# A change to a kernel

A Trainium2 kernel in Tile for eight cores. Each change is traced through the code before it is run; then its result is given, and at the end why.

## The inputs

From the reference program:

~~~python
D_MODEL = 1024
BATCH = 1
SEQ = 1024
DEPTH = 2
N_MIXERS = 2
N_S5_LAYERS = (DEPTH + 1) // 2
N_ATTN_LAYERS = DEPTH // 2
N_META = 16
GRID_W = 64
HEAD_DIM = 64
N_Q_HEADS = D_MODEL // HEAD_DIM
N_KV_HEADS = N_Q_HEADS // 4
Q_PER_KV = N_Q_HEADS // N_KV_HEADS
QKV_WIDTH = (N_Q_HEADS + 2 * N_KV_HEADS) * HEAD_DIM
QUERY_BLOCK = 128
ROPE_THETA = 10000.0
ROPE_AXIS_DIM = HEAD_DIM // 2
QK_EPS = 1e-6
S5_GROUP_CH = 16
S5_GROUPS = D_MODEL // S5_GROUP_CH
S5_STATE = 64
S5_DT_MIN = 1e-3
S5_DT_MAX = 1e-1
D_FF = -(-8 * D_MODEL // (3 * 256)) * 256
LN_EPS = 1e-5
DEEPNORM_ALPHA = (2.0 * DEPTH) ** 0.25
DEEPNORM_BETA = (8.0 * DEPTH) ** -0.25
kernel_name = "hybrid_s5_gqa_deepnorm_encoder"
~~~

The reference program's inputs, by name, type and shape, before any split over the cores:

~~~text
x: bfloat16 [1, 1024, 1024]
meta_tokens: bfloat16 [16, 1024]
s5_lambda_re: bfloat16 [1, 2, 64, 64]
s5_lambda_im: bfloat16 [1, 2, 64, 64]
s5_log_dt: bfloat16 [1, 2, 64]
s5_b_re: bfloat16 [1, 2, 64, 64, 16]
s5_b_im: bfloat16 [1, 2, 64, 64, 16]
s5_c_re: bfloat16 [1, 2, 64, 16, 64]
s5_c_im: bfloat16 [1, 2, 64, 16, 64]
s5_d: bfloat16 [1, 1024]
s5_w_glu: bfloat16 [1, 1024, 1024]
s5_w_out: bfloat16 [1, 1024, 1024]
attn_w_qkv: bfloat16 [1, 1024, 1536]
attn_q_gain: bfloat16 [1, 64]
attn_k_gain: bfloat16 [1, 64]
attn_w_out: bfloat16 [1, 1024, 1024]
ffn_w_gate: bfloat16 [2, 1024, 2816]
ffn_w_up: bfloat16 [2, 1024, 2816]
ffn_w_down: bfloat16 [2, 2816, 1024]
ln_gain: bfloat16 [2, 2, 1024]
ln_bias: bfloat16 [2, 2, 1024]
~~~

## The kernel

This version passes the check below.

~~~python
import contextlib
import math
import numpy as np
import concourse.bass as bass
import concourse.tile as tile
from concourse import mybir
F32 = mybir.dt.float32
I32 = mybir.dt.int32
BF = mybir.dt.bfloat16
FP = mybir.dt.float16
AF = mybir.ActivationFunctionType
ALU = mybir.AluOpType
AX = mybir.AxisListType
ENG = mybir.EngineType
LNEXP = "natural_log_exp_and_others"
ALL8 = ("core_a", "core_b", "hbm")
GROUPS = [list(range(8))]
D = 1024
NT = 144
ALPHA = float((2.0 * 2) ** 0.25)
MAGIC = 12582912.0
TWO_PI = 6.283185
LN_EPS = 1e-5
QK_EPS = 1e-6
NCH = 130
def input_shard_spec():
    return {
        "s5_lambda_re": (None, None, ALL8, None),
        "s5_lambda_im": (None, None, ALL8, None),
        "s5_log_dt": (None, None, ALL8),
        "s5_b_re": (None, None, ALL8, None, None),
        "s5_b_im": (None, None, ALL8, None, None),
        "s5_c_re": (None, None, ALL8, None, None),
        "s5_c_im": (None, None, ALL8, None, None),
        "s5_d": (None, ALL8),
    }
def _rope_table():
    rows = np.repeat(np.arange(16), 64).astype(np.float32)
    cols = np.tile(np.arange(64), 16).astype(np.float32)
    inv = (10000.0 ** (-np.arange(0, 32, 2, dtype=np.float32) / np.float32(32))).astype(np.float32)
    ar, ac = rows[:, None] * inv[None], cols[:, None] * inv[None]
    cos = np.concatenate([np.cos(ar), np.cos(ar), np.cos(ac), np.cos(ac)], 1)
    sin = np.concatenate([-np.sin(ar), np.sin(ar), -np.sin(ac), np.sin(ac)], 1)
    return np.concatenate([cos, sin], 1).astype(np.float32)
def _const_table():
    fwd_b, bwd_b = 7 - np.arange(8), np.arange(8)
    fwd_c, bwd_c = np.arange(9), 8 - np.arange(9)
    kk = np.stack([np.concatenate([fwd_b, fwd_c]), np.concatenate([bwd_b, bwd_c])])
    kk = np.repeat(kk[:, None, :], 4, 1).reshape(-1)
    row = np.concatenate([kk, np.arange(NCH)]).astype(np.float32)
    return np.concatenate([np.eye(128, dtype=np.float32), np.tile(row[None], (128, 1))], 1)
class K:
    pass
def kernel(tc, ins, outs):
    nc = tc.nc
    S = K()
    S.tc, S.nc, S.ins = tc, nc, ins
    consts = nc.inline_tensor(_const_table(), name="consts_tab")
    rope = nc.inline_tensor(_rope_table(), name="rope_tab")
    with (
        tc.sbuf_pool(name="wp", bufs=18) as wp,
        tc.sbuf_pool(name="cp", bufs=1) as cp,
        tc.manual_schedule(engines={ENG.Pool, ENG.Activation, ENG.DVE, ENG.PE, ENG.SP}),
        contextlib.ExitStack() as stack,
    ):
        S.wp, S.cp = wp, cp
        S.npp = 0
        def open_ps():
            S.npp += 1
            S.pst = contextlib.ExitStack()
            S.pp = S.pst.enter_context(tc.psum_pool(name="pp%d" % S.npp, bufs=8))
        def close_ps():
            S.pst.close()
        def ps(shape, dt=F32):
            return S.pp.tile(shape, dt, tag="ps", name="ps")
        S.ps, S.open_ps, S.close_ps = ps, open_ps, close_ps
        open_ps()
        stack.callback(close_ps)
        cst = cp.tile([128, 128 + 8 * 17 + NCH], F32, name="cst")
        s5 = K()
        s5.lam = cp.tile([8, 3, 128], BF, name="lam")
        s5.ldt = cp.tile([8, 2], BF, name="ldt")
        nc.scalar.dma_start(out=cst[:], in_=consts[:, :])
        nc.sync.dma_start(out=s5.lam[:, 1, :], in_=ins["s5_lambda_im"][0].rearrange("d (gp g2) n -> (d gp) (g2 n)", g2=2))
        nc.scalar.dma_start(out=s5.ldt[:], in_=ins["s5_log_dt"][0].rearrange("d (gp g2) -> (d gp) g2", g2=2))
        nc.scalar.dma_start(out=s5.lam[:, 0, :], in_=ins["s5_lambda_re"][0].rearrange("d (gp g2) n -> (d gp) (g2 n)", g2=2))
        nc.scalar.preload_act_table_set("exp_and_others")
        pid = nc.sync.partition_id()
        load_s5(S, s5, pid)
        xrow = cp.tile([128, D], BF, name="xrow")
        nc.sync.dma_start(out=xrow[:], in_=ins["x"][0, bass.ds(pid * 128, 128), :])
        mrow = cp.tile([16, D], BF, name="mrow")
        nc.sync.dma_start(out=mrow[:], in_=ins["meta_tokens"][:, :])
        csr = cp.tile([128, 128], F32, name="csr")
        nc.sync.dma_start(out=csr[:], in_=rope[bass.ds(pid * 128, 128), :])
        lnr = cp.tile([64, 128], BF, name="lnr")
        nc.sync.dma_start(out=lnr[0:32, :], in_=ins["ln_gain"][:, :, :].rearrange("i j (n p) -> (i j n) p", p=128))
        nc.sync.dma_start(out=lnr[32:64, :], in_=ins["ln_bias"][:, :, :].rearrange("i j (n p) -> (i j n) p", p=128))
        qkg = cp.tile([128, 2, 64], BF, name="qkg")
        nc.sync.dma_start(out=qkg[:, 0, :], in_=ins["attn_q_gain"][0, :].partition_broadcast(128))
        nc.sync.dma_start(out=qkg[:, 1, :], in_=ins["attn_k_gain"][0, :].partition_broadcast(128))
        S.idf = cst[:, 0:128]
        idb = cp.tile([128, 128], BF, name="idb")
        idh = cp.tile([128, 128], FP, name="idh")
        def make_ident():
            nc.vector.tensor_copy(idb[:], S.idf)
            nc.vector.tensor_copy(idh[:], S.idf)
        S.make_ident = make_ident
        ones = cp.tile([128, 128], BF, name="ones")
        nc.gpsimd.memset(ones[:], 1.0 / D)
        cb = cp.tile([128, 4], F32, name="cb")
        nc.gpsimd.memset(cb[:, 0:1], math.pi / 2)
        nc.gpsimd.memset(cb[:, 1:2], LN_EPS)
        nc.gpsimd.memset(cb[:, 2:3], QK_EPS)
        S.cb, S.idb, S.idh, S.ones, S.cst = cb, idb, idh, ones, cst
        W = weight_stream(S)
        w_glu = [W.cols(ins["s5_w_glu"][0], 256 * i, 256) for i in range(4)]
        w_so = [W.cols(ins["s5_w_out"][0], 256 * i, 256) for i in range(4)]
        wg0, wu0 = [], []
        for i in range(11):
            wg0.append(W.cols(ins["ffn_w_gate"][0], 256 * i, 256))
            wu0.append(W.cols(ins["ffn_w_up"][0], 256 * i, 256))
        gT = s5_mixer(S, s5)
        S.lnp = cp.tile([128, 64], F32, name="lnp")
        p = ps([128, 64], BF)
        nc.tensor.transpose(p[:], lnr[:], idb[0:64, 0:64])
        nc.vector.tensor_copy(S.lnp[:], p[:])
        xT = cp.tile([128, 8, NT], F32, name="xT")
        for hf in range(2):
            p = ps([128, 4, 128], BF)
            for n in range(4):
                k = hf * 4 + n
                nc.tensor.transpose(p[:, n, :], xrow[:, k * 128:(k + 1) * 128], idb[:])
            nc.scalar.activation(xT[:, hf * 4:hf * 4 + 4, 0:128], p[:], AF.Copy, scale=ALPHA)
        p = ps([128, 8, 16], BF)
        for k in range(8):
            nc.tensor.transpose(p[:, k, :], mrow[:, k * 128:(k + 1) * 128], idb[0:16, 0:16])
        nc.scalar.activation(xT[:, :, 128:NT], p[:], AF.Copy, scale=ALPHA)
        r3 = cp.tile([128, D], F32, name="r3")
        st3 = cp.tile([128, 2, 6], F32, name="st3")
        with (
            tc.sbuf_pool(name="fmp", bufs=1) as fm,
            tc.sbuf_pool(name="atp", bufs=1) as ap,
        ):
            S.cp = fm
            def at(shape, dt, name, bufs=1):
                return ap.tile(shape, dt, name=name, tag=name, bufs=bufs)
            att = attn_setup(S, csr, qkg, at)
            z = fm.tile([128, 8, NT], BF, name="z")
            for b in range(3):
                ns = list(range(b * 3, min(8, b * 3 + 3)))
                p = ps([128, 3, NT])
                for i, n in enumerate(ns):
                    for k in range(8):
                        nc.tensor.matmul(p[:, i, :], w_glu[n // 2][:, k, (n % 2) * 128:(n % 2) * 128 + 128], gT[:, k, :], start=(k == 0), stop=(k == 7))
                th = fm.tile([128, 3, NT], FP, name="th", bufs=2)
                nc.scalar.activation(th[:, 0:len(ns)], p[:, 0:len(ns)], AF.Tanh, scale=0.5)
                nc.vector.scalar_tensor_tensor(z[:, ns[0]:ns[-1] + 1], th[:, 0:len(ns)], 1.0, gT[:, ns[0]:ns[-1] + 1], ALU.add, ALU.mult)
            nc.scalar.preload_act_table_set(LNEXP)
            def evict1(r, p, sl):
                nc.vector.scalar_tensor_tensor(r, p, 0.5, xT[:, sl], ALU.mult, ALU.add)
            h1 = proj_ln(S, lambda n, k: w_so[n // 2][:, k, (n % 2) * 128:(n % 2) * 128 + 128], z, 8, evict1, 0)
            nc.scalar.preload_act_table_set("silu_and_others")
            wd0 = [W.rows(ins["ffn_w_down"][0], 256 * i, 2) for i in range(11)]
            hid = ffn_up(S, h1, wg0, wu0, NT)
            nc.scalar.preload_act_table_set(LNEXP)
            w_kv = [W.part(ins["attn_w_qkv"][0], 512 * i, 4, 1024, 512) for i in range(2)]
            w_q = [[W.part(ins["attn_w_qkv"][0], 512 * i, 4, 512 * j, 512) for i in range(2)] for j in range(2)]
            def evict2(r, p, sl):
                nc.vector.scalar_tensor_tensor(r, h1[:, sl], ALPHA, p, ALU.mult, ALU.add)
            h2 = proj_ln(S, lambda n, k: wd0[k // 2][:, k % 2, n * 128:(n + 1) * 128], hid, 22, evict2, 1)
            wg1, wu1, w_ao = [], [], []
            def later_weights():
                w_ao.extend(W.rows(ins["attn_w_out"][0], 256 * i, 2) for i in range(4))
                for i in range(11):
                    wg1.append(W.cols(ins["ffn_w_gate"][1], 256 * i, 256))
                    wu1.append(W.cols(ins["ffn_w_up"][1], 256 * i, 256))
            attention(S, att, at, r3, st3, h2, w_kv, w_q, w_ao, later_weights)
            wd1 = [W.rows(ins["ffn_w_down"][1], 256 * i, 2) for i in range(11)]
        with tc.sbuf_pool(name="fin", bufs=1) as fn:
            S.cp = fn
            g3 = fn.tile([128, 4, D], BF, name="g3")
            for i, (nm, l) in enumerate((("ln_gain", 0), ("ln_bias", 0), ("ln_gain", 1), ("ln_bias", 1))):
                nc.scalar.dma_start(out=g3[:, i, :], in_=ins[nm][1, l, :].partition_broadcast(128))
            h3 = fn.tile([128, D], FP, name="h3")
            mv, rs = ln_scale(S, st3)
            h3f = fn.tile([128, 8, 128], FP, name="h3f")
            for hf in range(2):
                hs = slice(hf * 512, hf * 512 + 512)
                nc.vector.tensor_scalar(h3[:, hs], r3[:, hs], mv[:, 0:1], rs[:], ALU.subtract, ALU.mult)
                nc.vector.tensor_tensor(h3[:, hs], h3[:, hs], g3[:, 0, hs], ALU.mult)
                nc.vector.tensor_tensor(h3[:, hs], h3[:, hs], g3[:, 1, hs], ALU.add)
                p = ps([128, 4, 128], FP)
                for n in range(4):
                    k = hf * 4 + n
                    nc.tensor.transpose(p[:, n, :], h3[:, k * 128:(k + 1) * 128], idh[:])
                nc.scalar.copy(h3f[:, hf * 4:hf * 4 + 4, :], p[:])
            nc.scalar.preload_act_table_set("silu_and_others")
            hid1 = ffn_up(S, h3f, wg1, wu1, 128)
            nc.scalar.preload_act_table_set(LNEXP)
            r4 = fn.tile([128, D], F32, name="r4")
            st4 = fn.tile([128, 2, 6], F32, name="st4")
            for hf in range(2):
                p = ps([128, 512])
                for k in range(22):
                    nc.tensor.matmul(p[:], hid1[:, k, :], wd1[k // 2][:, k % 2, hf * 512:(hf + 1) * 512], start=(k == 0), stop=(k == 21))
                nc.vector.scalar_tensor_tensor(r4[:, hf * 512:(hf + 1) * 512], h3[:, hf * 512:(hf + 1) * 512], ALPHA, p[:], ALU.mult, ALU.add)
                nc.vector.bn_stats(st4[:, hf, :], r4[:, hf * 512:(hf + 1) * 512])
            mv, rs = ln_scale(S, st4)
            xo = fn.tile([128, D], FP, name="xo")
            ob = fn.tile([128, 4, 256], BF, name="ob")
            oall = fn.tile([128, 4, 8, 256], BF, name="oall")
            with tc.collective(replica_groups=GROUPS, shared_outs=[oall[:]], sems=4) as cc:
                incs = []
                for q in range(4):
                    qs = slice(q * 256, q * 256 + 256)
                    nc.vector.tensor_scalar(xo[:, qs], r4[:, qs], mv[:, 0:1], rs[:], ALU.subtract, ALU.mult)
                    nc.vector.tensor_tensor(xo[:, qs], xo[:, qs], g3[:, 2, qs], ALU.mult)
                    nc.vector.tensor_tensor(ob[:, q], xo[:, qs], g3[:, 3, qs], ALU.add)
                    incs.append(cc.remote_dma_broadcast_einops(oall[:, q], ob[:, q], remote_sem=cc.sems[q], repeat="R p f -> S p R f"))
                for q in range(4):
                    cc.wait_inc(cc.sems[q], incs[q], acquire=[oall[:, q]])
            for q in range(4):
                nc.sync.dma_start(out=outs[0][0, :, q * 256:(q + 1) * 256].rearrange("(r p) f -> p r f", r=8), in_=oall[:, q])
def weight_stream(S):
    nc, wp = S.nc, S.wp
    class Stream:
        def new(self):
            return wp.tile([128, 2048], BF, tag="w", name="w")
        def cols(self, w, c0, n):
            t = self.new()[:].rearrange("p (k c) -> p k c", k=8)
            nc.sync.dma_start(out=t, in_=w[:, c0:c0 + n].rearrange("(k p) c -> p k c", p=128))
            return t
        def rows(self, w, r0, nk):
            t = self.new()[:].rearrange("p (k c) -> p k c", k=nk)
            nc.sync.dma_start(out=t, in_=w[r0:r0 + 128 * nk, :].rearrange("(k p) c -> p k c", p=128))
            return t
        def part(self, w, r0, nk, c0, n):
            t = self.new()[:].rearrange("p (k c) -> p k c", k=nk)
            nc.sync.dma_start(out=t, in_=w[r0:r0 + 128 * nk, c0:c0 + n].rearrange("(k p) c -> p k c", p=128))
            return t
    return Stream()
def load_s5(S, s, pid):
    nc, ins, cp = S.nc, S.ins, S.cp
    s.xc = cp.tile([128, 8, 128], BF, name="xc")
    nc.sync.dma_start(out=s.xc[:], in_=ins["x"][0, :, bass.ds(pid * 128, 128)].rearrange("(j t) c -> j t c", t=8))
    s.xm = cp.tile([2, 8, 128], BF, name="xm")
    nc.sync.dma_start(out=s.xm[:], in_=ins["meta_tokens"][:, bass.ds(pid * 128, 128)].rearrange("(j t) c -> j t c", t=8))
    s.b = cp.tile([128, 2, 8, 16], BF, name="bload")
    for i, nm in enumerate(("s5_b_re", "s5_b_im")):
        nc.scalar.dma_start(out=s.b[:, i, :, :], in_=ins[nm][0].rearrange("d (gp g2) n c -> (g2 n) (d gp) c", g2=2))
    s.c = cp.tile([128, 2, 2, 2, 64], BF, name="cload")
    for i, nm in enumerate(("s5_c_re", "s5_c_im")):
        for dup in range(2):
            nc.sync.dma_start(out=s.c[:, i, :, dup, :], in_=ins[nm][0].rearrange("d g c n -> (g c) d n"))
    s.d = cp.tile([8, 16], BF, name="dload")
    nc.scalar.dma_start(out=s.d[:], in_=ins["s5_d"][0].rearrange("(g c) -> g c", c=16))
    return s
def s5_mixer(S, s):
    nc, tc, cp, ps = S.nc, S.tc, S.cp, S.ps
    V, A, G, T = nc.vector, nc.scalar, nc.gpsimd, nc.tensor
    gT = cp.tile([128, 8, NT], BF, name="gT")
    gs = cp.tile([128, 8, NT], BF, name="gs")
    gmeta = cp.tile([128, 2, 8], BF, name="gmeta")
    with tc.sbuf_pool(name="s5p", bufs=1) as sp:
        def t(shape, dt, name, tag=None, bufs=1):
            return sp.tile(shape, dt, name=name, tag=tag or name, bufs=bufs)
        tt, ts = V.tensor_tensor, V.tensor_scalar
        bp = t([128, 2, 8, 136], BF, "bp")
        cw = t([128, 2, 8, 2, 16, 9], BF, "cw")
        tp = t([128, 4, 2, 8, 2, 16], BF, "toep")
        pst = [t([128, 8, 132], BF, "pst%d" % i) for i in range(4)]
        cwv = cw[:].rearrange("p r q g c k -> p (r q) (g c k)")
        G.memset(cwv[0:64, :, 144:288], 0.0)
        G.memset(cwv[64:128, :, 0:144], 0.0)
        V.memset(bp[:], 0.0)
        V.memset(tp[:].rearrange("p a b c d e -> p (a b c d e)"), 0.0)
        for o in pst:
            V.memset(o[:, 0:4, 0:2], 0.0)
            V.memset(o[:, 4:8, 131:132], 0.0)
        S.make_ident()
        V.tensor_copy(s.lam[:, 2, :].rearrange("p (a n) -> p a n", a=2), s.ldt[:].unsqueeze(2).to_broadcast([8, 2, 64]))
        p = ps([128, 3, 8], BF)
        for i in (2, 0, 1):
            T.transpose(p[:, i, :], s.lam[:, i, :], S.idb[0:8, 0:8])
        lr, li, dt = (t([128, 8], F32, n) for n in ("lr", "li", "dt"))
        A.activation(dt[:], p[:, 2, :], AF.Exp)
        V.tensor_copy(lr[:], p[:, 0, :])
        V.tensor_copy(li[:], p[:, 1, :])
        ea, f1, r1 = (t([128, 8], F32, n) for n in ("ea", "f1", "r1"))
        tt(ea[:], lr[:], dt[:], ALU.mult)
        V.scalar_tensor_tensor(f1[:], li[:], 1.0 / (2 * math.pi), dt[:], ALU.mult, ALU.mult)
        kk = S.cst[:, 128:128 + 136].rearrange("p (q k) -> p q k", k=17)
        jj = S.cst[:, 264:264 + NCH]
        def bc(a, n):
            return a.unsqueeze(2).to_broadcast([128, 8, n])
        ke = t([128, 8, 17], F32, "ke")
        tt(ke[:], bc(ea[:], 17), kk, ALU.mult)
        mag = t([128, 8, 17], F32, "mag")
        m8 = t([128, 8], F32, "m8")
        A.activation(m8[:], ea[:], AF.Exp, scale=8.0)
        A.activation(mag[:], ke[:], AF.Exp)
        A.preload_act_table_set("trig_and_small")
        ts(r1[:], f1[:], MAGIC, MAGIC, ALU.add, ALU.subtract)
        tt(f1[:], f1[:], r1[:], ALU.subtract)
        def frac_steps(base, mult, shape, name):
            ang, rr = (t(shape, F32, name + x) for x in "ab")
            yield ang, rr
            eng = G if name == "jt" else V
            eng.tensor_tensor(ang[:], base, mult, ALU.mult)
            ts(rr[:], ang[:], MAGIC, MAGIC, ALU.add, ALU.subtract)
            yield
            eng.tensor_tensor(ang[:], ang[:], rr[:], ALU.subtract)
            ts(rr[:].bitcast(I32), ang[:].bitcast(I32), 0x7FFFFFFF, None, ALU.bitwise_and)
            yield
        fs = frac_steps(bc(f1[:], 17), kk, [128, 8, 17], "pt")
        pf, pa = next(fs)
        next(fs)
        next(fs)
        psn, pcs = t([128, 8, 17], F32, "psn"), t([128, 8, 17], F32, "pcs")
        A.activation(psn[:], pf[:], AF.Sin, scale=TWO_PI)
        A.activation(pcs[:], pa[:], AF.Sin, scale=-TWO_PI, bias=S.cb[:, 0:1])
        f8, r8 = t([128, 8], F32, "f8"), t([128, 8], F32, "r8")
        ts(f8[:], f1[:], 8.0, None, ALU.mult)
        den, tmp = t([128, 8], F32, "den"), t([128, 8], F32, "tmp")
        tt(den[:], lr[:], lr[:], ALU.mult)
        ts(r8[:], f8[:], MAGIC, MAGIC, ALU.add, ALU.subtract)
        tt(tmp[:], li[:], li[:], ALU.mult)
        tt(f8[:], f8[:], r8[:], ALU.subtract)
        tt(den[:], den[:], tmp[:], ALU.add)
        js = frac_steps(bc(f8[:], NCH), jj.unsqueeze(1).to_broadcast([128, 8, NCH]), [128, 8, NCH], "jt")
        jf, ja = next(js)
        u = t([128, 8, NCH], BF, "u")
        xg = t([128, 8, 16, 8], BF, "xg")
        xmg = t([2, 8, 16, 8], BF, "xmg")
        A.copy(xmg[:], s.xm[:].rearrange("j s (g c) -> j g c s", c=16))
        bx = t([128, 2, 8, 16, 8], BF, "bx")
        for i in range(2):
            G.tensor_copy(bx[:, i].rearrange("p q c s -> p (q c) s"), s.b[:, i].rearrange("p q c -> p (q c)").unsqueeze(2).to_broadcast([128, 128, 8]))
        dx = t([8, 16, 8], BF, "dx")
        V.tensor_copy(dx[:], s.d[:].unsqueeze(2).to_broadcast([8, 16, 8]))
        V.tensor_copy(xg[:], s.xc[:].rearrange("j s (g c) -> j g c s", c=16))
        V.reciprocal(den[:], den[:])
        pre, pim = t([128, 8, 17], F32, "pre"), t([128, 8, 17], F32, "pim")
        tt(pre[:], pcs[:], mag[:], ALU.mult)
        tt(pim[:], psn[:], mag[:], ALU.mult)
        tt(lr[:], lr[:], den[:], ALU.mult)
        tt(li[:], li[:], den[:], ALU.mult)
        nr, ni = t([128, 8], F32, "nr"), t([128, 8], F32, "ni")
        for q0, k in ((0, 6), (4, 1)):
            ts(nr[:, q0:q0 + 4], pre[:, q0:q0 + 4, k], -1.0, None, ALU.add)
            V.tensor_copy(ni[:, q0:q0 + 4], pim[:, q0:q0 + 4, k])
        cr, ci = t([128, 8], F32, "cr"), t([128, 8], F32, "ci")
        m1, m2 = t([128, 8], F32, "m1"), t([128, 8], F32, "m2")
        tt(cr[:], nr[:], lr[:], ALU.mult)
        tt(m1[:], ni[:], li[:], ALU.mult)
        tt(ci[:], ni[:], lr[:], ALU.mult)
        tt(m2[:], nr[:], li[:], ALU.mult)
        tt(cr[:], cr[:], m1[:], ALU.add)
        tt(ci[:], ci[:], m2[:], ALU.subtract)
        next(js)
        ba = t([128, 2, 8, 8], BF, "ba")
        bt = t([128, 4, 8, 8], F32, "bt")
        crb, cib = bc(cr[:], 8), bc(ci[:], 8)
        tt(bt[:, 0], pre[:, :, 0:8], crb, ALU.mult)
        tt(bt[:, 1], pim[:, :, 0:8], cib, ALU.mult)
        tt(bt[:, 2], pim[:, :, 0:8], crb, ALU.mult)
        tt(bt[:, 3], pre[:, :, 0:8], cib, ALU.mult)
        tt(ba[:, 0], bt[:, 0], bt[:, 1], ALU.subtract)
        tt(ba[:, 1], bt[:, 2], bt[:, 3], ALU.add)
        prb, pib = t([128, 8, 9], BF, "prb"), t([128, 8, 9], BF, "pib")
        V.tensor_copy(prb[:], pre[:, :, 8:17])
        V.tensor_copy(pib[:], pim[:, :, 8:17])
        p = ps([128, 8], BF)
        T.transpose(p[:], dx[:].rearrange("p a b -> p (a b)"), S.idb[0:8, 0:8])
        dcol = t([128, 8], F32, "dcol")
        A.copy(dcol[:], p[:])
        dd = t([128, 8, 128], BF, "dd")
        for q in range(2):
            p = ps([128, 4, NCH], BF)
            for i in range(4):
                g = q * 4 + i
                T.transpose(p[:, i, 0:2], xmg[:, g].rearrange("j c s -> j (c s)"), S.idb[0:2, 0:2])
                T.transpose(p[:, i, 2:NCH], xg[:, g].rearrange("j c s -> j (c s)"), S.idb[:])
            A.copy(u[:, q * 4:q * 4 + 4, :], p[:])
        csb = t([128, 2, 8, 16], BF, "csb")
        for i in range(2):
            p = ps([128, 2, 128], BF)
            for d in range(2):
                T.transpose(p[:, d, :], s.c[:, i, d].rearrange("p a b -> p (a b)"), S.idb[:])
            pv = p[:].rearrange("p d (gp g2 c) -> p d gp g2 c", g2=2, c=16)
            for g2 in range(2):
                A.activation(csb[g2 * 64:g2 * 64 + 64, i].rearrange("p (d gp) c -> p d gp c", d=2), pv[g2 * 64:g2 * 64 + 64, :, :, g2, :], AF.Copy, scale=1.0 - 2.0 * i)
        cx = t([128, 2, 8, 16, 9], BF, "cx")
        for i in range(2):
            A.copy(cx[:, i].rearrange("p q c s -> p (q c) s"), csb[:, i].rearrange("p q c -> p (q c)").unsqueeze(2).to_broadcast([128, 128, 9]))
        m8t = t([128, 8, NCH], F32, "m8t")
        A.copy(m8t[:, :, 1:NCH], bc(m8[:], NCH - 1))
        def bq(a, n):
            return a.unsqueeze(2).to_broadcast([128, 8, 16, n])
        bw = t([128, 2, 8, 16, 8], BF, "bw")
        xs = [t([128, 8, 16, 8], BF, "bwx%d" % i, "bwx%d" % (i % 2)) for i in range(4)]
        ys = [t([128, 8, 16, 9], BF, "cwx%d" % i) for i in range(4)]
        wt = t([128, 2, 8, 128], BF, "wt")
        wps = []
        def wtr(c):
            p = ps([128, 8, 128], BF)
            for q in range(8):
                T.transpose(p[:, q, :], bw[:, c, q].rearrange("p a b -> p (a b)"), S.idb[:])
            wps.append(p)
        tt(xs[0][:], bq(ba[:, 0], 8), bx[:, 0], ALU.mult)
        tt(xs[1][:], bq(ba[:, 1], 8), bx[:, 1], ALU.mult)
        tt(bw[:, 0], xs[0][:], xs[1][:], ALU.subtract)
        wtr(0)
        next(js)
        tt(xs[2][:], bq(ba[:, 0], 8), bx[:, 1], ALU.mult)
        tt(xs[3][:], bq(ba[:, 1], 8), bx[:, 0], ALU.mult)
        tt(bw[:, 1], xs[2][:], xs[3][:], ALU.add)
        wtr(1)
        tsn, tcs, tns = (t([128, 8, NCH], BF, n) for n in ("tsn", "tcs", "tns"))
        A.activation(tsn[:], jf[:], AF.Sin, scale=TWO_PI)
        A.copy(wt[:, 0], wps[0][:])
        A.activation(tcs[:], ja[:], AF.Sin, scale=-TWO_PI, bias=S.cb[:, 0:1])
        G.memset(m8t[:, :, 0:1], 0.0)
        G.tensor_tensor(ys[0][:], bq(prb[:], 9), cx[:, 0], ALU.mult)
        G.tensor_tensor(ys[2][:], bq(prb[:], 9), cx[:, 1], ALU.mult)
        tt(ys[1][:], bq(pib[:], 9), cx[:, 1], ALU.mult)
        V.tensor_copy(wt[:, 1], wps[1][:])
        tt(ys[3][:], bq(pib[:], 9), cx[:, 0], ALU.mult)
        for c in range(2):
            G.tensor_copy(bp[:, c, 0:4, 7:135].rearrange("p q (c s) -> p q c s", s=8)[:, :, :, 0], bw[:, c, 0:4, :, 7])
            G.tensor_copy(bp[:, c, 4:8, 7:135].rearrange("p q (c s) -> p q c s", s=8)[:, :, :, 0], bw[:, c, 4:8, :, 0])
        cwf = t([128, 2, 8, 16, 9], BF, "cwf", "cx")
        tt(cwf[:, 0], ys[0][:], ys[1][:], ALU.add)
        def cwcopy(c, eng):
            for g2 in range(2):
                hs = slice(g2 * 64, g2 * 64 + 64)
                eng(cw[hs, c, :, g2].rearrange("p q c k -> p q (c k)"), cwf[hs, c].rearrange("p q c k -> p q (c k)"))
        cwcopy(0, G.tensor_copy)
        w = t([128, 2, 8, NCH], BF, "wrot")
        ws = t([128, 2, 8, NCH], BF, "wscan")
        vall = []
        for d in range(2):
            vs = []
            for c in range(2):
                v = t([128, 4, NCH], BF, "v", "v", 4)
                for gq in range(2):
                    p = ps([128, 2, NCH])
                    for i in range(2):
                        gp = gq * 2 + i
                        for g2 in range(2):
                            g = gp * 2 + g2
                            rhs = u[:, g, :] if d == 0 else u[:, g, ::-1]
                            T.matmul(p[g2 * 64:g2 * 64 + 64, i, :], wt[:, c, d * 4 + gp, g2 * 64:g2 * 64 + 64], rhs, start=True, stop=True, skip_group_check=True)
                    A.copy(v[:, gq * 2:gq * 2 + 2, :], p[:])
                vs.append(v)
            vall.append(vs)
            if d == 0:
                A.activation(tns[:], jf[:], AF.Sin, scale=-TWO_PI)
                A.preload_act_table_set("gelu_and_others")
        for d in range(2):
            vs = vall[d]
            sl = slice(d * 4, d * 4 + 4)
            for c in range(2):
                x, y = t([128, 4, NCH], BF, "rot", "rot", 4), t([128, 4, NCH], BF, "rot", "rot", 4)
                tt(x[:], vs[c][:], tcs[:, sl], ALU.mult)
                tt(y[:], vs[1 - c][:], tsn[:, sl], ALU.mult)
                tt(w[:, c, sl], x[:], y[:], ALU.subtract if c else ALU.add)
                if d == 0 and c == 0:
                    tt(cwf[:, 1], ys[2][:], ys[3][:], ALU.subtract)
                    cwcopy(1, A.copy)
                V.tensor_tensor_scan(ws[:, c, sl].rearrange("p q j -> p (q j)"), m8t[:, sl].rearrange("p q j -> p (q j)"), w[:, c, sl].rearrange("p q j -> p (q j)"), 0.0, ALU.mult, ALU.add)
            for i, (c, tab) in enumerate(((0, tcs), (1, tns), (1, tcs), (0, tsn))):
                o = pst[i]
                dst = o[:, 0:4, 2:132] if d == 0 else o[:, 4:8, 130:0:-1]
                tt(dst, ws[:, c, sl], tab[:, sl], ALU.mult)
        for g in range(8):
            A.activation(dd[:, g], S.idb[:], AF.Copy, scale=dcol[:, g:g + 1])
        pq = [ps([128, 4, 8, 16]) for _ in range(2)]
        for c in range(2):
            for gp in range(4):
                for sidx in range(8):
                    for d in range(2):
                        for g2 in range(2):
                            hs = slice(g2 * 64, g2 * 64 + 64)
                            q = d * 4 + gp
                            lhsT = bp[hs, c, q, 7 - sidx:135 - sidx]
                            if d == 0:
                                rhs, o = cw[hs, c, q, g2, :, 0:8 - sidx], pq[g2][:, gp, sidx:8, :]
                            else:
                                rhs, o = cw[hs, c, q, g2, :, 8 - sidx:9], pq[g2][:, gp, 0:sidx + 1, :]
                            T.matmul(o.rearrange("p t c -> p c t"), lhsT, rhs, start=(gp == 0 and sidx == 0 and c == 0 and d == 0), stop=False, skip_group_check=True)
        for gp in range(4):
            for g2 in range(2):
                T.matmul(pq[g2][:, gp].rearrange("p t c -> p c t"), S.idb[:], dd[:, gp * 2 + g2], start=False, stop=(gp == 3), skip_group_check=True)
        for g2 in range(2):
            A.copy(tp[:, :, g2, :, g2, :], pq[g2][:])
        gtok = gs[:, :, 0:128].rearrange("p s (j t) -> p s j t", t=8)
        trios = ((0, 3), (3, 3), (6, 2))
        py = [ps([128, 3, NCH]) for _ in trios]
        for d, (t0, n), p in [(0, a, b) for a, b in zip(trios, py)] + [(1, a, b) for a, b in zip(trios, py)]:
            if True:
                for k4 in range(4):
                    for i in range(n):
                        for gp in range(4):
                            q = d * 4 + gp
                            lhsT = cw[:, k4 // 2, q, :, :, t0 + i + 1 - d].rearrange("p a c -> p (a c)")
                            rhs = pst[k4][:, q, 1:131] if d == 0 else pst[k4][:, q, 2:132]
                            T.matmul(p[gp * 32:gp * 32 + 32, i, :], lhsT, rhs, start=(d == 0 and k4 == 0 and i == 0), stop=False, skip_group_check=True)
            if d == 0:
                continue
            for i in range(n):
                for g2 in range(2):
                    for gp in range(4):
                        T.matmul(p[gp * 32:gp * 32 + 32, i, :], tp[:, gp, g2, t0 + i].rearrange("p a c -> p (a c)"), u[:, gp * 2 + g2, :], start=False, stop=(i == n - 1 and g2 == 1), skip_group_check=True)
            A.activation(gmeta[:].rearrange("p j t -> p t j")[:, t0:t0 + n], p[:, 0:n, 0:2], AF.Gelu)
            for i in range(n):
                A.activation(gtok[:, :, :, t0 + i], p[:, i, 2:NCH].rearrange("p (s j) -> p s j", s=8), AF.Gelu)
        V.tensor_copy(gs[:, :, 128:NT], gmeta[:].rearrange("p j t -> p (j t)").unsqueeze(1).to_broadcast([128, 8, 16]))
        with tc.collective(replica_groups=GROUPS, shared_outs=[gT[:]], sems=1) as cc:
            (ra,) = cc.sems
            i1 = cc.remote_dma_broadcast_einops(gT[:], gs[:], remote_sem=ra, rearrange="R p S f -> S p R f")
            cc.wait_inc(ra, i1, acquire=[gT[:]])
    return gT
def proj_ln(S, wsel, src, nk, evict, idx):
    nc, cp, ps = S.nc, S.cp, S.ps
    V, A, T = nc.vector, nc.scalar, nc.tensor
    r = cp.tile([128, 8, NT], FP, name="rr", tag="rr", bufs=1)
    rq = cp.tile([128, 8, NT], BF, name="rq", tag="rq", bufs=1)
    st = ps([128, 2, NT])
    pieces = ((0, 3), (3, 6), (6, 7), (7, 8))
    def stats(a, b):
        for n in range(a, b):
            T.matmul(st[:, 0], S.ones[:], r[:, n], start=(n == 0), stop=(n == 7), skip_group_check=True)
            T.matmul(st[:, 1], S.ones[:], rq[:, n], start=False, stop=(n == 7), skip_group_check=True)
    for j, (a, b) in enumerate(pieces):
        p = ps([128, 3, NT])
        for n in range(a, b):
            for k in range(nk):
                T.matmul(p[:, n - a, :], wsel(n, k), src[:, k, :], start=(k == 0), stop=(k == nk - 1))
        if j:
            stats(*pieces[j - 1])
        evict(r[:, a:b], p[:, 0:b - a], slice(a, b))
        A.activation(rq[:, a:b], r[:, a:b], AF.Square)
    stats(*pieces[-1])
    msq = cp.tile([128, NT], F32, name="msq", tag="msq", bufs=1)
    var = cp.tile([128, NT], F32, name="var", tag="var", bufs=1)
    rs = cp.tile([128, NT], FP, name="rsd", tag="rsd", bufs=1)
    x = cp.tile([128, 8, NT], FP, name="xn", tag="xn", bufs=1)
    h = cp.tile([128, 8, NT], FP, name="hf", tag="hf", bufs=2)
    mean = cp.tile([128, NT], FP, name="mean", tag="mean", bufs=1)
    A.activation(msq[:], st[:, 0], AF.Square)
    A.copy(mean[:], st[:, 0])
    V.tensor_tensor(var[:], st[:, 1], msq[:], ALU.subtract)
    A.activation(var[:], var[:], AF.Ln, bias=S.cb[:, 1:2])
    A.activation(rs[:], var[:], AF.Exp, scale=-0.5)
    for c in range(2):
        V.tensor_tensor(x[:, c * 4:c * 4 + 4], r[:, c * 4:c * 4 + 4], mean[:].unsqueeze(1).to_broadcast([128, 4, NT]), ALU.subtract)
    for c in range(2):
        V.tensor_tensor(x[:, c * 4:c * 4 + 4], x[:, c * 4:c * 4 + 4], rs[:].unsqueeze(1).to_broadcast([128, 4, NT]), ALU.mult)
        for k in range(c * 4, c * 4 + 4):
            g, bb = S.lnp[:, idx * 8 + k:idx * 8 + k + 1], S.lnp[:, 32 + idx * 8 + k:33 + idx * 8 + k]
            if k in (3, 6, 7):
                A.activation(h[:, k], x[:, k], AF.Identity, scale=g, bias=bb)
            else:
                V.tensor_scalar(h[:, k], x[:, k], g, bb, ALU.mult, ALU.add)
    return h
def ln_scale(S, st):
    nc, cp = S.nc, S.cp
    V, A = nc.vector, nc.scalar
    mv = cp.tile([128, 2], F32, name="bmv", tag="bmv", bufs=2)
    V.bn_aggr(mv[:], st[:].rearrange("p a b -> p (a b)"))
    rs = cp.tile([128, 1], F32, name="brs", tag="brs", bufs=2)
    A.activation(rs[:], mv[:, 1:2], AF.Ln, bias=S.cb[:, 1:2])
    A.activation(rs[:], rs[:], AF.Exp, scale=-0.5)
    return mv, rs
def ffn_up(S, hf, wg, wu, n):
    nc, cp, ps = S.nc, S.cp, S.ps
    per = 512 // n
    hid = cp.tile([128, 22, n], BF, name="hid", tag="hid", bufs=1)
    for f0 in range(0, 22, per):
        fs = list(range(f0, min(22, f0 + per)))
        pg, pu = ps([128, per, n]), ps([128, per, n])
        for p, w in ((pg, wg), (pu, wu)):
            for i, f in enumerate(fs):
                for k in range(8):
                    nc.tensor.matmul(p[:, i, :], w[f // 2][:, k, (f % 2) * 128:(f % 2) * 128 + 128], hf[:, k, :], start=(k == 0), stop=(k == 7))
        sg = cp.tile([128, per, n], FP, name="sg", tag="sg", bufs=2)
        nc.scalar.activation(sg[:, 0:len(fs)], pg[:, 0:len(fs)], AF.Silu)
        nc.vector.tensor_tensor(hid[:, f0:f0 + len(fs)], pu[:, 0:len(fs)], sg[:, 0:len(fs)], ALU.mult)
    return hid
def rms_rope(S, t, p, np_, nh, ct, st, out, tag):
    nc = S.nc
    V, A = nc.vector, nc.scalar
    pv = p.rearrange("p (h d) -> p h d", d=64)
    sq = t([128, nh, 64], FP, "sq" + tag)
    ss = t([128, nh], F32, "ss" + tag)
    xn = t([128, nh, 64], FP, "xn" + tag)
    a = t([128, nh, 64], FP, "ra" + tag)
    b = t([128, nh, 64], FP, "rb" + tag)
    def s1():
        A.activation(sq[0:np_], pv, AF.Square, scale=0.125)
    def s2():
        V.tensor_reduce(ss[0:np_], sq[0:np_], AX.X, ALU.add)
    def s3():
        A.activation(ss[0:np_], ss[0:np_], AF.Ln, bias=S.cb[0:np_, 2:3])
        A.activation(ss[0:np_], ss[0:np_], AF.Exp, scale=-0.5)
    def s4():
        V.tensor_tensor(xn[0:np_], pv, ss[0:np_].unsqueeze(2).to_broadcast([np_, nh, 64]), ALU.mult)
        if st is None:
            V.tensor_tensor(out, xn[0:np_], ct, ALU.mult)
            return
        V.tensor_tensor(a[:], xn[:], ct, ALU.mult)
        xv = xn[:].rearrange("p h (a b c) -> p (h a) b c", a=2, b=2)
        V.tensor_tensor(b[:].rearrange("p h (a b c) -> p (h a) b c", a=2, b=2), xv[:, :, ::-1, :], st.rearrange("p h (a b c) -> p (h a) b c", a=2, b=2), ALU.mult)
        V.tensor_tensor(out, a[:], b[:], ALU.add)
    return s1, s2, s3, s4
def attn_setup(S, csr, qkg, t):
    nc = S.nc
    V, G = nc.vector, nc.gpsimd
    a = K()
    base = t([128, 2, 2, 64], F32, "ropeb")
    for i, sc in ((0, 0.125), (1, 1.0)):
        g = qkg[:, i, :]
        V.scalar_tensor_tensor(base[:, i, 0, :], csr[:, 0:64], sc, g, ALU.mult, ALU.mult)
        gv = g.rearrange("p (a b c) -> p a b c", a=2, b=2)
        sv = csr[:, 64:128].rearrange("p (a b c) -> p a b c", a=2, b=2)
        ov = base[:, i, 1, :].rearrange("p (a b c) -> p a b c", a=2, b=2)
        for b in range(2):
            V.scalar_tensor_tensor(ov[:, :, b], sv[:, :, b], sc, gv[:, :, 1 - b], ALU.mult, ALU.mult)
    a.ctq, a.stq = t([128, 16, 64], FP, "ctq"), t([128, 16, 64], FP, "stq")
    a.ctk, a.stk = t([128, 4, 64], FP, "ctk"), t([128, 4, 64], FP, "stk")
    for o, i, j, nh in ((a.ctk, 1, 0, 4), (a.stk, 1, 1, 4), (a.ctq, 0, 0, 16), (a.stq, 0, 1, 16)):
        G.tensor_copy(o[:], base[:, i, j, :].unsqueeze(1).to_broadcast([128, nh, 64]))
    a.kg4 = t([16, 4, 64], FP, "kg4")
    G.tensor_copy(a.kg4[:], qkg[0:16, 1, :].unsqueeze(1).to_broadcast([16, 4, 64]))
    a.kall = t([128, 8, 512], FP, "kall")
    a.vall = t([128, 8, 260], FP, "vall")
    a.kmt = t([128, 4, 16], FP, "kmt")
    a.vloc = t([128, 4, 65], FP, "vloc")
    a.vmt = t([16, 4, 65], FP, "vmt")
    a.qt = t([128, 16, 128], FP, "qt")
    G.memset(a.kall[64:128], 0.0)
    G.memset(a.kall[64:65], 1.0)
    G.memset(a.kmt[64:128], 0.0)
    G.memset(a.kmt[64:65], 1.0)
    G.memset(a.vloc[:, :, 64:65], 1.0)
    G.memset(a.vmt[:, :, 64:65], 1.0)
    G.memset(a.qt[64:128], 0.0)
    return a
def attention(S, a, t, r3, st3, h2, w_kv, w_q, w_ao, later_weights):
    nc, tc, ps = S.nc, S.tc, S.ps
    V, A, G, T = nc.vector, nc.scalar, nc.gpsimd, nc.tensor
    kall, vall, kmt, vmt, qt = a.kall, a.vall, a.kmt, a.vmt, a.qt
    pk, pm = ps([128, 512]), ps([16, 512])
    pqs = [ps([128, 512]) for _ in range(2)]
    def qmm(j):
        for k in range(8):
            T.matmul(pqs[j][:], h2[:, k, 0:128], w_q[j][k // 4][:, k % 4, :], start=(k == 0), stop=(k == 7))
    kr = t([128, 4, 64], FP, "kr")
    qr = t([128, 16, 64], FP, "qr")
    kmr = t([16, 4, 64], FP, "kmr")
    rk = rms_rope(S, t, pk[:, 0:256], 128, 4, a.ctk[:], a.stk[:], kr[:], "k")
    rq = [rms_rope(S, t, pqs[j][:], 128, 8, a.ctq[:, j * 8:j * 8 + 8], a.stq[:, j * 8:j * 8 + 8], qr[:, j * 8:j * 8 + 8], "q%d" % j) for j in range(2)]
    rm = rms_rope(S, t, pm[:, 0:256], 16, 4, a.kg4[:], None, kmr[:], "m")
    kloc = t([64, 512], FP, "kloc")
    for k in range(8):
        T.matmul(pk[:], h2[:, k, 0:128], w_kv[k // 4][:, k % 4, :], start=(k == 0), stop=(k == 7))
    rk[0]()
    rk[1]()
    rk[2]()
    rk[3]()
    qmm(0)
    A.copy(a.vloc[:, :, 0:64], pk[:, 256:512].rearrange("p (h d) -> p h d", d=64))
    p = ps([64, 4, 128], FP)
    for h in range(4):
        T.transpose(p[:, h, :], kr[:, h, :], S.idh[:])
    A.copy(kloc[:], p[:].rearrange("p h t -> p (h t)"))
    with tc.collective(replica_groups=GROUPS, shared_outs=[kall[0:64], vall[:]], sems=2) as cc:
        ra, rb = cc.sems
        i1 = cc.remote_dma_broadcast_einops(kall[0:64], kloc[:], remote_sem=ra, repeat="R p f -> S p R f")
        i2 = cc.remote_dma_broadcast_einops(vall[:], a.vloc[:].rearrange("p h d -> p (h d)"), remote_sem=rb, repeat="R p f -> S p R f")
        cc.wait_inc(ra, i1, acquire=[kall[0:64]])
        cc.wait_inc(rb, i2, acquire=[vall[:]])
    gate = t([128, 8], FP, "gate")
    nc.sync.dma_start(out=gate[:], in_=vall[:, 0, 0:8])
    later_weights()
    rq[0][0]()
    rq[0][1]()
    rq[0][2]()
    rq[0][3]()
    qmm(1)
    for k in range(8):
        T.matmul(pm[:], h2[:, k, 128:NT], w_kv[k // 4][:, k % 4, :], start=(k == 0), stop=(k == 7))
    def qtr(j):
        p = ps([64, 8, 128], FP)
        for h in range(8):
            T.transpose(p[:, h, :], qr[:, j * 8 + h, :], S.idh[:])
        A.copy(qt[0:64, j * 8:j * 8 + 4], p[:, 0:4])
        A.copy(qt[0:64, j * 8 + 4:j * 8 + 8], p[:, 4:8])
    qtr(0)
    rq[1][0]()
    rm[0]()
    rq[1][1]()
    rm[1]()
    rq[1][2]()
    rm[2]()
    rm[3]()
    A.copy(vmt[:, :, 0:64], pm[:, 256:512].rearrange("p (h d) -> p h d", d=64))
    p = ps([64, 4, 16], FP)
    for h in range(4):
        T.transpose(p[:, h, :], kmr[:, h, :], S.idh[0:16, 0:16])
    A.copy(kmt[0:64], p[:])
    rq[1][3]()
    res = t([128, D], FP, "res")
    for hf in range(2):
        p = ps([128, 4, 128], FP)
        for n in range(4):
            T.transpose(p[:, n, :], h2[:, hf * 4 + n, 0:128], S.idh[:])
        A.activation(res[:, hf * 512:(hf + 1) * 512], p[:].rearrange("p n c -> p (n c)"), AF.Copy, scale=ALPHA)
    qtr(1)
    pmeta = ps([128, 16, 16])
    for h in range(16):
        T.matmul(pmeta[:, h, :], qt[:, h, :], kmt[:, h // 4, :], start=(h == 0), stop=(h == 15), skip_group_check=True)
    mx = t([128, 16, 3], F32, "mx")
    V.tensor_reduce(mx[:, :, 2], pmeta[:], AX.X, ALU.max)
    S.close_ps()
    osb = t([128, 16, 64], FP, "osb")
    nm = t([128, 16], FP, "nm")
    ot = t([128, 8, 128], FP, "ot")
    with (
        tc.psum_pool(name="pa", bufs=2) as pa,
    ):
        pts, avs = {}, {}
        def p1(h):
            for hf in range(2):
                p = pa.tile([128, 4, 128], F32, tag="p1", name="p1")
                T.matmul(p[:], qt[:, h, :], kall[:, hf * 4:hf * 4 + 4, (h // 4) * 128:(h // 4) * 128 + 128], start=True, stop=True)
                V.tensor_reduce(mx[:, h, hf:hf + 1], p[:].rearrange("p a b -> p (a b)"), AX.X, ALU.max)
        def negmax(g):
            V.tensor_reduce(nm[:, g * 4:g * 4 + 4], mx[:, g * 4:g * 4 + 4], AX.X, ALU.max, negate=True)
            p = pa.tile([65, 512], F32, tag="ms", name="pnm")
            for i in range(4):
                T.matmul(p[64:65, i * 128:(i + 1) * 128], nm[:, g * 4 + i:g * 4 + i + 1], S.idh[:], start=(i == 0), stop=(i == 3), skip_group_check=True)
            V.tensor_copy(qt[64:65, g * 4:g * 4 + 4].rearrange("p a q -> p (a q)"), p[64:65, :])
            pts[g] = t([128, 9, 512], FP, "pt", bufs=2)
        def p2(g, i):
            rhs = qt[:, g * 4:g * 4 + 4].rearrange("p a q -> p (a q)")
            pt = pts[g]
            p = pa.tile([128, 2, 512], F32, tag="p2", name="p2")
            if i < 4:
                for j in range(2):
                    T.matmul(p[:, j], kall[:, 2 * i + j, g * 128:(g + 1) * 128], rhs, start=True, stop=True)
                A.activation(pt[:, 2 * i:2 * i + 2], p[:], AF.Exp)
            else:
                T.matmul(p[0:16, 0], kmt[:, g, :], rhs, start=True, stop=True)
                A.activation(pt[0:16, 8], p[0:16, 0], AF.Exp)
        def av(g, i):
            if i == 0:
                avs[g] = pa.tile([128, 4, 65], F32, tag="ms", name="pav")
            p, pt = avs[g], pts[g]
            for r in range(9):
                n = 128 if r < 8 else 16
                v = vall[:, r, g * 65:(g + 1) * 65] if r < 8 else vmt[:, g, :]
                T.matmul(p[:, i, :], pt[0:n, r, i * 128:(i + 1) * 128], v, start=(r == 0), stop=(r == 8))
        def norm(g):
            p = avs[g]
            rc = t([128, 4], F32, "rc", bufs=2)
            V.reciprocal(rc[:], p[:, :, 64])
            V.tensor_tensor(osb[:, g * 4:g * 4 + 4], p[:, :, 0:64], rc[:].unsqueeze(2).to_broadcast([128, 4, 64]), ALU.mult)
        def otr(g):
            p = pa.tile([128, 2, 128], FP, tag="ms", name="pot")
            for j in range(2):
                i = g * 2 + j
                T.transpose(p[:, j, :], osb[:, 2 * i:2 * i + 2].rearrange("p a d -> p (a d)"), S.idh[:])
            V.tensor_copy(ot[:, 2 * g:2 * g + 2], p[:])
        for i in range(4):
            p1(i)
        negmax(0)
        for g in range(4):
            for i in range(4):
                if g < 3:
                    p1((g + 1) * 4 + i)
                p2(g, i)
                if g > 0:
                    av(g - 1, i)
            p2(g, 4)
            if g > 0:
                norm(g - 1)
            if g < 3:
                negmax(g + 1)
            if g > 0:
                otr(g - 1)
        for i in range(4):
            av(3, i)
        norm(3)
        otr(3)
        for hf in range(2):
            p = pa.tile([128, 512], F32, tag="p1", name="po")
            for k in range(8):
                T.matmul(p[:], ot[:, k, :], w_ao[k // 2][:, k % 2, hf * 512:(hf + 1) * 512], start=(k == 0), stop=(k == 7))
            V.tensor_tensor(r3[:, hf * 512:(hf + 1) * 512], res[:, hf * 512:(hf + 1) * 512], p[:], ALU.add)
            V.bn_stats(st3[:, hf, :], r3[:, hf * 512:(hf + 1) * 512])
    S.open_ps()
~~~

## The check

Each version is built for the chip and then run in the instruction-level simulator with its race detector on. The run must end, and the outputs must be finite and agree with the reference within bounds. A version can fail by a data race, a semaphore race, a deadlock, NaN or inf, wrong values, a read of memory that it has not written, or a refusal by the build. The simulator fills memory that was never written with NaN and refuses most reads of bytes that still belong to an earlier tile. Tile gives a tile its slot at its first write; tiles of one tag take their slots in the order in which the code first writes them, while other ready work may be reordered; a deadlock over slots is found when the kernel is built.

## Change 1, to the kernel above

~~~diff
--- before.py
+++ after.py
@@ -4,6 +4,7 @@
 import concourse.bass as bass
 import concourse.tile as tile
 from concourse import mybir
+from concourse.libnrt import PhysicalAddress, get_dma_mask_from_physical, logical_to_physical_core_id
 F32 = mybir.dt.float32
 I32 = mybir.dt.int32
 BF = mybir.dt.bfloat16
@@ -138,6 +139,10 @@
         nc.scalar.activation(xT[:, :, 128:NT], p[:], AF.Copy, scale=ALPHA)
         r3 = cp.tile([128, D], F32, name="r3")
         st3 = cp.tile([128, 2, 6], F32, name="st3")
+        gp3 = stack.enter_context(tc.sbuf_pool(name="gp3", bufs=1))
+        g3 = gp3.tile([128, 4, D], BF, name="g3")
+        for i, (nm, l) in enumerate((("ln_gain", 0), ("ln_bias", 0), ("ln_gain", 1), ("ln_bias", 1))):
+            nc.scalar.dma_start(out=g3[:, i, :], in_=ins[nm][1, l, :].partition_broadcast(128))
         with (
             tc.sbuf_pool(name="fmp", bufs=1) as fm,
             tc.sbuf_pool(name="atp", bufs=1) as ap,
@@ -179,9 +184,6 @@
             wd1 = [W.rows(ins["ffn_w_down"][1], 256 * i, 2) for i in range(11)]
         with tc.sbuf_pool(name="fin", bufs=1) as fn:
             S.cp = fn
-            g3 = fn.tile([128, 4, D], BF, name="g3")
-            for i, (nm, l) in enumerate((("ln_gain", 0), ("ln_bias", 0), ("ln_gain", 1), ("ln_bias", 1))):
-                nc.scalar.dma_start(out=g3[:, i, :], in_=ins[nm][1, l, :].partition_broadcast(128))
             h3 = fn.tile([128, D], FP, name="h3")
             mv, rs = ln_scale(S, st3)
             h3f = fn.tile([128, 8, 128], FP, name="h3f")
@@ -210,16 +212,26 @@
             xo = fn.tile([128, D], FP, name="xo")
             ob = fn.tile([128, 4, 256], BF, name="ob")
             oall = fn.tile([128, 4, 8, 256], BF, name="oall")
+            for q in range(4):
+                qs = slice(q * 256, q * 256 + 256)
+                nc.vector.tensor_scalar(xo[:, qs], r4[:, qs], mv[:, 0:1], rs[:], ALU.subtract, ALU.mult)
+                nc.vector.tensor_tensor(xo[:, qs], xo[:, qs], g3[:, 2, qs], ALU.mult)
+                nc.vector.tensor_tensor(ob[:, q], xo[:, qs], g3[:, 3, qs], ALU.add)
             with tc.collective(replica_groups=GROUPS, shared_outs=[oall[:]], sems=4) as cc:
-                incs = []
-                for q in range(4):
-                    qs = slice(q * 256, q * 256 + 256)
-                    nc.vector.tensor_scalar(xo[:, qs], r4[:, qs], mv[:, 0:1], rs[:], ALU.subtract, ALU.mult)
-                    nc.vector.tensor_tensor(xo[:, qs], xo[:, qs], g3[:, 2, qs], ALU.mult)
-                    nc.vector.tensor_tensor(ob[:, q], xo[:, qs], g3[:, 3, qs], ALU.add)
-                    incs.append(cc.remote_dma_broadcast_einops(oall[:, q], ob[:, q], remote_sem=cc.sems[q], repeat="R p f -> S p R f"))
-                for q in range(4):
-                    cc.wait_inc(cc.sems[q], incs[q], acquire=[oall[:, q]])
+                for arm in tc.SwitchCoreId([ENG.Pool], n=512):
+                    rank = arm.logical % 8
+                    to = logical_to_physical_core_id(arm.logical - rank, arm.node_id_4, trn_type="TRN2")
+                    pa = PhysicalAddress.from_phys(to, node_id=arm.node_id_4)
+                    mask = get_dma_mask_from_physical(arm.pa.phys, to)
+                    for q in range(4):
+                        cc.remote_dma(oall[:, q, rank], ob[:, q], remote_sem=cc.sems[q], pid=pa.pnc, routing_id=pa.rid, dma_engine_mask=mask)
+                    if rank == 0:
+                        total = sum(
+                            bin(get_dma_mask_from_physical(logical_to_physical_core_id(arm.logical + r, arm.node_id_4, trn_type="TRN2"), to)).count("1")
+                            for r in range(8)
+                        )
+                        for q in range(4):
+                            cc.wait_inc(cc.sems[q], total, acquire=[oall[:, q]])
             for q in range(4):
                 nc.sync.dma_start(out=outs[0][0, :, q * 256:(q + 1) * 256].rearrange("(r p) f -> p r f", r=8), in_=oall[:, q])
 def weight_stream(S):
~~~

### Trace

1. Hunks, in order.
 - The import adds `PhysicalAddress`, `get_dma_mask_from_physical` and `logical_to_physical_core_id`.
 - `g3` moves from pool `fin` to a new pool `gp3`, opened on `stack` after `st3`. Shape [128, 4, 1024] BF, 8192 bytes per partition. Its four ACT-queue loads move with it.
 - The block in `fin` that made and loaded `g3` goes away.
 - The tail's three vector operations per q leave the collective and run before it. The broadcast of `ob` becomes `cc.remote_dma(oall[:, q, rank], ob[:, q], ...)` inside `tc.SwitchCoreId([ENG.Pool], n=512)`, and `wait_inc` moves under `if rank == 0`. Touched: `oall`, `ob`, `cc.sems[0..3]`. The output loop on `nc.sync` is not changed.

2. Does `gp3` fit? It lives beside `wp`, `cp`, `fmp` and `atp`.
 - `wp`: 18 × 4096 = 73728.
 - `cp`: about 27.6 thousand bytes, chiefly `cst` 1576, `xrow` and `mrow` 4096, `xc` and `xm` 4096, `gT` and `gs` 4608, `xT` 4608, `r3` 4096.
 - `fmp`: about 25.3 thousand, with `hid` 6336 and `hf` 2 × 2304.
 - `atp`: about 65.8 thousand, with `pt` 2 × 9216, `kall` 8192, `vall` 4160 and the rope temporaries about 12.4 thousand.
 - With 8192 more, the sum is near 200.7 thousand. The Trainium skill's SBUF page gives about 208 KiB usable, 212992 bytes. Some 12 thousand remain, so space does not refuse it.

3. Is the lifetime of `gp3` nested properly? `gT = s5_mixer(S, s5)` returned earlier, so `s5p` has closed. `fmp` and `atp` open after `gp3` and close before `fin` opens. `stack` closes `gp3` after `fin` has gone. The callback `close_ps` concerns PSUM, a separate space. Nesting holds.

4. Could the moved `g3` loads collide with `s5p` tiles or deadlock the ACT queue? The bytes may be old `s5p` bytes, and Tile's releases order the first write of `g3` after their readers. Those readers are PE, ACT and DVE instructions written before this point. ACT's own Gelu work stands earlier in its queue, and none of the readers needs `g3`. No cycle appears. The readers `g3[:, 0, hs]` to `g3[:, 3, qs]` come later under the same name, with all four rows i = 0..3 loaded.

5. Does moving the vector work out of the collective change values? For q = 0, `xo[:, 0:256]` is made from `r4`, `mv` and `rs`, scaled by `g3[:, 2]`, shifted by `g3[:, 3]` into `ob[:, 0]`. For q = 3 the slice is 768:1024 and `ob[:, 3]`. Every byte of `ob` is written before any send. Same formulas, same dtypes, all SBUF operands starting at partition 0.

6. Sends, by rank. For `arm.logical` = 0, rank = 0, `to` is the physical id of logical core 0; q = 0 writes `oall[:, 0, 0]` with shape [128, 256], matching `ob[:, 0]`. For logical 3, rank = 3, `arm.logical - rank` = 0, and the destination is `oall[:, q, 3]` on core 0. For logical 7, `oall[:, q, 7]` on core 0. So core 0 gets all eight rows of R for each of four q, 32 disjoint blocks. The output view `"(r p) f -> p r f"` with r = 8 expects that layout, so core 0's data is placed correctly.

7. Does core 0's wait count match? `total` sums popcounts of the masks from each `arm.logical + r`, r = 0..7, to `to`. Each sender passes the same function's mask, computed with `arm.pa.phys`. If each masked engine posts one increment, the sum is what arrives on `cc.sems[q]`. The skill's DMA page says each participating engine posts a +1 for ordinary DMAs; how `remote_dma` counts under a mask is in lines not printed. The deliberate sum over senders is consistent. Four semaphores keep the four q apart, so no increment for q = 1 can fill the wait for q = 0.

8. Is the receiver's `oall` free when a remote write arrives? `shared_outs=[oall[:]]` with `GROUPS` is still given to the collective, which is where readiness would be agreed. Its inside is not printed. The output reads on core 0 name `oall[:, q]`, which `acquire=[oall[:, q]]` covers in the rank 0 arm.

9. Who writes `oall` on core 3? Following every write: in core 3's arm the only remote write goes to core 0, through `pid=pa.pnc, routing_id=pa.rid`. In core 0's arm the write goes to core 0 itself. Arms 1 to 7 all address core 0. No memset of `oall` exists. Thus on cores 1 to 7 not one byte of `oall` is ever written. The removed code sent to every core: `repeat="R p f -> S p R f"` delivered each `ob` to all S.

10. Is `oall` read on those cores? The loop `nc.sync.dma_start(out=outs[0][0, :, q * 256:(q + 1) * 256]..., in_=oall[:, q])` stands after the switch, outside any arm, and runs on every core. On core 3, q = 0 reads [128, 8, 256] of `oall[:, 0]`, and so on to q = 3. There `wait_inc` is not in the arm, so no wait is left to stall; the core goes straight to the read. The `fin` pool lies over bytes used before by `fmp` and `atp` tiles, so what the DMA meets is either never-written NaN or leftover bytes of another tile. The stated simulator rule refuses the latter.

11. Could something excuse the read? One possibility is a check that looks only at core 0's output, with `shared_outs` marking `oall` as claimed on every core; then the stray reads would just copy rubbish to unused outputs. Neither is printed. With core 0 alone counted, the earlier steps find nothing wrong. The check does list, as its own failure, a read of memory that the version has not written.

12. Weighing. Space, nesting, `g3`, the vector work and core 0's gather all close on printed lines. What remains is certain on every schedule: cores 1 to 7 run the output DMA from an `oall` nobody wrote. The read comes before any comparison of NaN outputs, so a memory-read failure should be met first, with NaN in an output as the next candidate. Doubt remains because the cores whose outputs count, and the bookkeeping of `shared_outs`, are not shown. The forecast is a failure by reading unwritten or stale bytes.

Verdict before the run: it reads memory that it has not written, or goes out of bounds (chance of passing: 36 in 100).

### Result

The version read memory that it had not written, or went out of bounds.

~~~text
concourse.bass_interp.WorkerFailure: Worker process crashed during simulation: 2 (exit code 1)
Worker 2 raised RuntimeError: Attempt to read data for sbuf tensor oall_3190 (id: 285) accessed memory that's potentially conflicting with
- hid_1427 (line 592, id: 172)
- sg_1796 (line 600, id: 179)
~~~

## Trying a fix

Steps 9 and 10 found it: on worker 2 the output DMA reads `oall_3190`, never written there, over the bytes of `hid_1427` and `sg_1796`. The gather fills `oall` only at rank 0, so the fix tried runs the output loop only there, in SP arms after the join.

~~~diff
--- before.py
+++ after.py
@@ -233,6 +233,8 @@
                         for q in range(4):
                             cc.wait_inc(cc.sems[q], total, acquire=[oall[:, q]])
-            for q in range(4):
-                nc.sync.dma_start(out=outs[0][0, :, q * 256:(q + 1) * 256].rearrange("(r p) f -> p r f", r=8), in_=oall[:, q])
+            for arm in tc.SwitchCoreId([ENG.SP], n=512):
+                if arm.logical % 8 == 0:
+                    for q in range(4):
+                        nc.sync.dma_start(out=outs[0][0, :, q * 256:(q + 1) * 256].rearrange("(r p) f -> p r f", r=8), in_=oall[:, q])
 def weight_stream(S):
     nc, wp = S.nc, S.wp
~~~

Ranks 1 to 7 then never read `oall`, while rank 0 reads the 32 blocks after the count announced for each q. No tile or space total changes. The new risks are a switch on SP with empty arms, and a check that also compares the outputs of ranks 1 to 7, which this version leaves unwritten. The second risk comes from the gather itself and weighs most. Chance of passing: 62 in 100.

The patched version passed the check.

The pass confirms that no core but the first of the group needs to read `oall`, and that the check accepts the outputs of ranks 1 to 7 unwritten. The patch cures the fault and keeps the whole change, adding only a second switch on SP. It gives up any output from those seven cores, which held no gathered data in the failing version either. The patched version was not run on a chip.

## Why change 1 failed

The check's own description and the message decide the case: the simulator refuses most reads of bytes that still belong to an earlier tile, and it refused this one. Before the change, `repeat="R p f -> S p R f"` wrote `oall` on every core, so the output loop could stand outside any arm. Where nothing refuses the read, cores 1 to 7 would send leftover bytes to their outputs, and whether anyone consumes them is not printed.

The trace in hindsight. The forecast was right, and steps 9 and 10 decided it. Step 10 is false in "so no wait is left to stall": the join pads the other arms to the largest count that any arm announced, so a read after it depends on that count on every core. The padding makes up what no sender adds on cores 1 to 7, so the read is still reached, as worker 2 shows.

Steps 7 and 8 rested on left-out lines. The patched version keeps the masks, `total`, the four semaphores and `shared_outs`, and its pass settles both for the simulator. Step 4 is false in naming only PE, ACT and DVE as readers of `s5p` tiles: Pool reads them too, as in `G.tensor_copy(bp[...], bw[...])` and `G.tensor_tensor(ys[0][:], ...)`. Its conclusion stands, since the patched version keeps the moved `g3` loads.

Step 11's doubt is settled too. `shared_outs` does not excuse the read, while the outputs of the other seven cores may stay unwritten, which fits its guess that the check looks only at core 0's output. Step 12's next candidate, NaN in an output, did not appear. Step 12 is false in saying that core 0's gather closes on printed lines: steps 7 and 8 had left the counting under a mask and the inside of the collective to lines that are not printed.

To carry over. When an all-to-all push becomes a gather to one core, list every core's later reads of the destination, inside and after the switch arms, and check that the bytes of each read are written on its own core.
